# A change to a kernel

A Trainium2 kernel in raw Bass. Each change is traced through the code before it is run; then its result is given, and at the end why.

## The inputs

From the reference program:

~~~python
D_MODEL = 1024
BATCH = 1
SEQ = 256
DEPTH = 2
GRID_W = 64
CTX_LEN = 256
D_MIX = 1024
HEAD_DIM = 64
EPS = 1e-6
A_GROUPS = 4
A_WIDTH = A_GROUPS * HEAD_DIM
CHUNK = 128
B_HEADS = 8
B_KV_HEADS = 2
B_GROUP = B_HEADS // B_KV_HEADS
B_WIDTH = B_HEADS * HEAD_DIM
B_KV_WIDTH = B_KV_HEADS * HEAD_DIM
Q_BLOCK = 128
ATTN_SCALE = HEAD_DIM ** -0.5
ROPE_THETA = 10000.0
HALF_ROT = HEAD_DIM // 2
ROPE_FREQS = HALF_ROT // 2
C_HEADS = 4
C_WIDTH = C_HEADS * HEAD_DIM
M_CHUNK = 128
F_BIAS_LO = 3.0
F_BIAS_HI = 6.0
SPLIT_SIZES = (A_WIDTH, A_WIDTH, A_WIDTH,
               B_WIDTH, B_KV_WIDTH, B_KV_WIDTH, B_WIDTH,
               C_WIDTH, C_WIDTH, C_WIDTH, C_WIDTH, C_WIDTH, 4 * C_HEADS)
D_IN = 3 * A_WIDTH + 2 * B_WIDTH + 2 * B_KV_WIDTH + 5 * C_WIDTH + 4 * C_HEADS
N_MIXERS = 2
N_A_LAYERS = (DEPTH + 1) // 2
N_B_LAYERS = DEPTH // 2
ATTN_SCALE_2 = HEAD_DIM ** -0.5
A_DILATED = ((128, 1), (512, 4), (2048, 16))
A_N_GROUPS = 3
B_HEADS_2 = D_MODEL // HEAD_DIM
def setup_inputs(seed=0):
    out = dict(first_inputs(seed))
    for name, value in second_inputs(seed + 1).items():
        if name != "x":
            out[name + "_2"] = value
    return out
def setup_inputs(seed=0):
    import zlib
    import numpy as np
    out = dict(_drawn_inputs(seed))
    spreads = {}
    factors = {'b_ada': 4.506,
     'g_norm': 5.502,
     'b_s': 8.0,
     'g_q': 8.0,
     'g_k': 8.0,
     'g_head': 8.0,
     'norm_mix_2': 8.0,
     'norm_ffn_2': 4.813,
     'rel_bias_2': 4.696,
     'a_q_norm_2': 8.0,
     'a_k_norm_2': 8.0,
     'b_f_bias_2': 8.0,
     'b_q_norm_2': 8.0,
     'b_k_norm_2': 8.0,
     'router_group_b_2': 7.751,
     'router_expert_b_2': 8.0}
    for name, (base, spread) in spreads.items():
        noise = np.random.default_rng([zlib.crc32(name.encode()), seed]).standard_normal(out[name].shape)
        drawn = base * np.exp(spread * noise) if base else spread * noise
        out[name] = __import__('jax').numpy.asarray(drawn.astype(out[name].dtype))
    for name, factor in factors.items():
        out[name] = (out[name] * factor).astype(out[name].dtype)
    return out
~~~

## The kernel

This version passes the check below. Parts that the changes do not touch are left out, as marked.

~~~python
from contextlib import ExitStack
import numpy as np
import concourse.bass as bass
from concourse import mybir
F32 = mybir.dt.float32
F32R = mybir.dt.float32r
ALU = mybir.AluOpType
ACT = mybir.ActivationFunctionType
AX = mybir.AxisListType
D = 1024
KB = D // 128
T = 4
LAT = (2, 3)
# ... lines 14 to 19 left out
D_IN = 3344
AU, AV, AZ, BQ, BK, BV, BZ, CQ, CK, CV, CO, CZ, CG = 0, 256, 512, 768, 1280, 1408, 1536, 2048, 2304, 2560, 2816, 3072, 3328
RING = 6
SLOT = 2048
GELU = 0.7978845608028654
N_EXP = 16
CONV = 3
FF = 256
PLACES = ((0,), (0, 1), (1,), (1,))
EXPERTS = [(s, e) for e in range(4) for s in (1, 0, 2, 3)]
MOE_UNITS = [(x, t) for x, (s, _) in enumerate(EXPERTS) for t in PLACES[s]]
MOE_ITEMS = [(0, 0), (0, 1)] + [it for x in range(1, N_EXP) for it in ((x, 0), (x, 1), (x - 1, 2))] + [(N_EXP - 1, 2)]
R_HOT, R_G16, R_LOGITS = 72, 192, 256
CHUNKS = [(3072, 3344), (1024, 1536), (512, 1024), (0, 512), (2048, 2560), (2560, 3072), (1536, 2048)]
CTX_LAST = [(3328, 3344), (1280, 1536), None, None, (2304, 2560), (2560, 2816), None]
# ... lines 35 to 38 left out
NK = 1230
# ... lines 40 to 51 stand in the diff
    return [(a, b, ([f for x, y, f in EVICT_BY if x <= a and b <= y] + [ACT.Copy])[0]) for a, b in zip(cuts, cuts[1:])]
def max_steps(group):
    t0, blocks, _ = group
    return [(t, a) for t in range(2) for a in range(2)] if blocks == 4 else [(None, a) for a in range(2)]
def ring_items():
    items = []
    def chunk(kind, layer, lo, hi):
        for half in range(2):
            items.append((kind, layer, lo, hi, half))
# ... lines 61 to 63 left out
    for n in range(len(CHUNKS)):
# ... lines 65 to 68 left out
        if n + 1 < len(CHUNKS):
            items.append(("win", 0, *CHUNKS[n + 1], 1))
    for c in MODS_DURING[0]:
# ... lines 72 to 77 stand in the diff
            chunk(kind, layer, c * 512, c * 512 + 512)
    for c in MODS_DURING[1]:
# ... lines 80 to 82 left out
    for half in range(2):
        for g in range(3):
# ... lines 85 to 93 stand in the diff
    items.append(("moe", 0))
# ... lines 95 to 100 stand in the diff
    items.append(("moe", 1))
    return items
def build(nc, A, out):
    es = ExitStack()
    with es:
        def sb(name, cols, rows=128):
# ... lines 107 to 113 left out
        XT = sb("XT", KB * 512).rearrange("p (k n) -> p k n", k=KB)
        p_at = nc.sbuf_base
        Pf = sb("P", T * D_IN)
        P = Pf.rearrange("p (t d) -> p t d", t=T)
        q_at = nc.sbuf_base
# ... lines 119 to 123 left out
        acc_at = nc.sbuf_base
        acc = sb("acc", 4 * 512).rearrange("p (a s n) -> p a s n", a=2, s=2)
        def split(name, cols, at):
# ... lines 127 to 133 stand in the diff
        GR = GRf.rearrange("p (s d) -> p s d", s=2)
# ... lines 135 to 141 left out
        M1 = sb("M1", 96).rearrange("p (l s j) -> p l s j", l=2, s=2)
        M2 = sb("M2", 96).rearrange("p (l j) -> p l j", l=2)
        A1 = sb("A1", 32).rearrange("p (l s j) -> p l s j", l=2, s=2)
# ... lines 145 to 158 left out
        pt_at = nc.sbuf_base
# ... lines 160 to 171 stand in the diff
        YP = split("YP", 2 * KB * 256, xt_at).rearrange("p (s k n) -> p s k n", s=2, k=KB)
        PH = split("PH", 12288, p_at)
        OH = split("OH", 2048, x_at)
        ps = es.enter_context(nc.psum_tensor("ps", [128, 4096], F32))[:, :]
        hankel = nc.dram_tensor("hankel", [2, 3, 48, HANKEL], F32).ap()
        def bank(b, lo=0, hi=512):
            return ps[:, b * 512 + lo:b * 512 + hi]
# ... lines 179 to 205 left out
        def S(name):
            if name not in sem:
                sem[name] = es.enter_context(nc.semaphore(name))
            return sem[name]
# ... lines 210 to 213 left out
        for name in ("const_in", "rows_in", "rows_late", "x_in", "oh_in", "chain_dve", "chain_act", "pe_freed", "dve_freed",
                     "vec_T", "vec_cols", "silu_e", "silu_done", "ada_sums", "ada_cols", "mods_done",
                     "sq_sum", "xs", "xs_T", "xt_act", "xt_dve", "proj", "evict", "a2d", "d2a", "p2d", "d2p",
                     "p2a", "a2p", "row_scores", "row_max", "row_sum", "row_log", "max_rows", "max_T", "shift_rows", "scores", "probs",
# ... lines 218 to 224 stand in the diff
        class Count:
            def __init__(self):
                self.n = {}
            def up(self, name, k=1):
                self.n[name] = self.n.get(name, 0) + k
                return self.n[name]
# ... lines 231 to 233 left out
        for it in items:
            flat += [it + item for item in MOE_ITEMS] if it[0] == "moe" else [it]
        index = {}
        for n, it in enumerate(flat):
            index[it] = n
        def slot(n):
            return ring[:, (n % RING) * SLOT:(n % RING + 1) * SLOT]
        def item_ready(eng, n):
            eng.wait_ge(full[n % RING], 16 * fills[n])
        fills, per_slot = [], [0] * RING
        for n, it in enumerate(flat):
            per_slot[n % RING] += 2 if it[0] == "moe" and it[3] < 2 else 1
            fills.append(per_slot[n % RING])
        def dma_item(sp, n):
# ... lines 248 to 252 left out
            else:
                kind, layer, lo, hi, half = it
                w = A[{"ada": "w_ada", "ada2": "w_ada_2", "win": "w_in", "wout": "w_out", "awin": "a_w_in_2",
                       "awout": "a_w_out_2", "bwin": "b_w_in_2", "bwout": "b_w_out_2"}[kind]]
                src = w[layer, half * 512:half * 512 + 512, lo:hi].rearrange("(k p) n -> p k n", p=128)
# ... lines 258 to 264 stand in the diff
                ada_items += 1
# ... lines 266 to 271 left out
            first = len(it) < 5 or it[4] == 0
# ... lines 273 to 281 stand in the diff
                    units_at[n] = units
# ... lines 283 to 323 left out
        def wout_block(q):
# ... lines 325 to 331 stand in the diff
            if 2 <= kb < 6:
# ... lines 333 to 450 left out
        def block_weights(kind, l, chunks, k, n):
            lo = chunks[n][1]
            it = index[(kind, l, lo, lo + 512, k // 4)]
# ... lines 454 to 466 stand in the diff
        SHIFT1 = [split(f"SHIFT1_{n}", 512, p_at + 4 * (2 * n * D_IN + AV)) for n in range(2)]
# ... lines 468 to 478 left out
        def dilated_chunks(half):
            out_ = []
            for g in range(3):
                lo = g * 3072 + half * 512
                out_ += [("q", lo, DQT[:, 4 * g:4 * g + 4, :]), ("k", lo + 1024, DKT[:, 4 * g:4 * g + 4, :]),
                         ("v", lo + 2048, DV[:, :, g])]
            return out_
        def forget_chunks():
            return [(kind, 1024 * a + 512 * h, (FQT[:, 4 * h:4 * h + 4, :], FKT[:, 4 * h:4 * h + 4, :],
                                                 FV[:, :, h, 64:1088].rearrange("p t (h n) -> p t h n", h=8)[:, :, :, 0:64])[a])
                    for a, kind in enumerate("qkv") for h in range(2)]
# ... lines 490 to 712 left out
        def dve_block2(dve, c, invert_rstd, link, to, tt, ts, from_act, from_pe, ada_ops, ada_cols, pending, mods, norm, row_max, split_max, columns_of, out_proj, v):
# ... lines 714 to 730 left out
            def qkv(item_kind, chunks, first, mod=None, beside={}):
# ... lines 732 to 736 left out
                for n in range(len(chunks) + 1):
                    if before in ("q", "k"):
                        for t in range(2):
                            dve.wait_ge(S("evict"), c.up("evict"))
# ... lines 741 to 747 left out
                    if n == len(chunks):
# ... lines 749 to 755 stand in the diff
# ... lines 756 to 765 left out
                    if mod and n % 3 == 2:
                        for _ in ops:
# ... lines 768 to 774 stand in the diff
# ... lines 775 to 783 left out
            def moe(i):
# ... lines 785 to 901 left out
# ... lines 902 to 909 stand in the diff
                    tt(YG[:, place, cols], bank(4 + 2 * place + n), GR[:, 0, cols], ALU.mult).then_inc(S("yg"), 1)
                for x, (s, e) in enumerate(EXPERTS):
                    us = [(t, 2 * (x % 2) + t, unit_moe(i, x, t)) for t in PLACES[s]]
# ... lines 913 to 959 left out
            def finals(p, b):
                dve.wait_ge(S("pv"), c.at("pv"))
# ... lines 962 to 969 stand in the diff
                    tt(lo, w, hi.bitcast(F32), ALU.subtract).then_inc(S("wo_lo_dve"), 1)
                def pair_low(p):
                    o, hi, lo = pair_hi_lo(p)
                    dve.wait_ge(S("o_hi"), p + 1)
                    tt(lo, o, hi.bitcast(F32), ALU.subtract).then_inc(S("o_lo"), 1)
# ... lines 975 to 1011 left out
                for _ in ops:
# ... lines 1013 to 1020 stand in the diff
# ... lines 1021 to 1055 left out
                out_of(7)
# ... lines 1057 to 1063 stand in the diff
            moe(0)
            norm(LAT, lambda s: A2[:, 1, 0, :], lambda s: M2[:, 1, 0:8], dst=XR)
            entrance("bwin", forget_chunks(), 18, 2)
            dve.wait_ge(S("evict"), c.up("evict", 2))
# ... lines 1068 to 1074 left out
            def sums_of_log_sigmoid():
                dve.wait_ge(S("cums"), 1)
                link(v.tensor_copy(CUM, bank(6, 384, 416).rearrange("p (t h) -> p t h", t=2)))
                link(v.memset(NCUM.bitcast(F32), 0.0))
# ... lines 1079 to 1085 stand in the diff
        def pe_block2(pe, c, mm, tp, keep_warm, ada, norm_by_tile, unit, project, from_dve, head, max_rows_transposed, row_bank, gate_rows, out_proj, gate_sets):
# ... lines 1087 to 1091 left out
            def qkv(item_kind, chunks, first, x, mod=False, beside={}):
# ... lines 1093 to 1097 left out
                for n in range(len(chunks)):
                    us = [c.up("proj") - 1 for _ in range(2)]
                    pe.wait_ge(S("evict"), us[1] - 3)
                    for k in range(8):
# ... lines 1102 to 1106 left out
                        for t in range(2):
                            ins = passes(bank(us[t] % 4), lambda s: tokens[n][t][:, s, k],
                                         lambda s: b[:, s], k == 0, k == 7)
                            if k == 7:
                                ins.then_inc(S("proj"), 1)
                        if k < 7:
                            ins.then_inc(S("b_used"), 1)
                        if k == 2 and n in beside:
                            beside[n]()
                        if k == 5 and before in ("q", "k"):
                            pe.wait_ge(S("o_used"), c.at("o_used"))
                            from_dve()
                            pe.wait_ge(S("a2p"), c.at("a2p"))
                            for t in range(2):
                                for a in range(4):
                                    ins = tp(bank(4 + t, 128 * a, 128 * a + 128),
# ... lines 1123 to 1130 stand in the diff
            def out_part(kind, g_col, pairs_ready):
                us = [(c.up("outp") - 1, t, n) for t in LAT for n in range(2)]
# ... lines 1133 to 1518 left out
                           for z in (ST, VWf[:, 0:260], VWf[:, 260:520])]
# ... lines 1520 to 1525 stand in the diff
# ... lines 1526 to 1531 left out
            pool.dma_start(hankel.rearrange("a g c j -> c (a g) j"),
                           Qf[0:48, 0:6 * HANKEL].rearrange("c (g j) -> c g j", g=6)).then_inc(S("hk_out"), 16)
            pool.wait_ge(S("hk_out"), 16)
            chained = 1
            def high(q):
# ... lines 1537 to 1540 left out
                if q >= 4:
                    name, value = win_block_used(q - 4)
                    pool.wait_ge(S(name), value)
# ... lines 1544 to 1546 left out
            for q in range(56):
                if q < 55:
                    high(q + 1)
# ... lines 1550 to 1556 stand in the diff
                        at = 16 * d + 4 * j
# ... lines 1558 to 1564 stand in the diff
                            item_ready(pool, it)
                        if q >= 4:
                            name, value = wout_block_used(q - 4)
                            pool.wait_ge(S(name), value)
# ... lines 1569 to 1571 left out
                        nc.gpsimd.tensor_tensor(lo, w, hi.bitcast(F32), ALU.subtract).then_inc(S("wout_lo"), 1)
            pool_block2(pool)
        @block.scalar
        def _(act):
# ... lines 1576 to 1608 left out
            def first_rows():
                for t in range(T):
                    act.wait_ge(S(f"x_in_{t}"), 16)
                    link(s_.activation(XS[:, t, :], X[:, t, :], ACT.Square, accum_out=ss[:, t:t + 1]))
                s_.activation(rstd, ss, ACT.Sqrt, scale=1.0 / D, bias=eps).then_inc(S("a2d"), 1)
                from_dve()
                for t in range(T):
                    s_.activation(XS[:, t, :], X[:, t, :], ACT.Identity, scale=rstd[:, t:t + 1]
                                  ).then_inc(S("xs"), 1)
            def normalized_rows(tiles):
                roots_ready()
                for t in tiles:
                    act.wait_ge(S("x_tile"), c.up("x_tile"))
                    link(s_.activation(XS[:, t, :], X[:, t, :], ACT.Square, accum_out=ss[:, t:t + 1]))
                    s_.activation(rstd[:, t:t + 1], ss[:, t:t + 1], ACT.Sqrt, scale=1.0 / D, bias=eps
                                  ).then_inc(S("a2d"), 1)
                    from_dve()
                    s_.activation(XS[:, t, :], X[:, t, :], ACT.Identity, scale=rstd[:, t:t + 1]
                                  ).then_inc(S("xs"), 1)
# ... lines 1628 to 1642 left out
            def norm(tiles, scale, shift, mods=0, dst=None):
                normalized_rows(tiles)
                if mods:
                    act.wait_ge(S("mods_done"), mods)
                transposed_rows(tiles, scale, shift, dst)
# ... lines 1648 to 1650 left out
            def transposed_block(k, tiles, scale, shift, dst=None):
                act.wait_ge(S("xs_T"), c.up("xs_T", 2) - 1)
                for s in ((0, 1) if len(tiles) == 4 else (0,)):
                    lo, hi = (256, 512) if s == 0 else (0, 256)
# ... lines 1655 to 1669 stand in the diff
                    if k + 2 < KB:
                        transposed_block(k + 2, range(T), scale, shift)
                    high(k)
                    high(k + 1)
            def evict(dst, src):
                u = c.up("evict") - 1
                act.wait_ge(S("proj"), u + 1)
                s_.activation(dst, src(bank(u % 4)), ACT.Copy).then_inc(S("evict"), 1)
            def from_dve():
                act.wait_ge(S("d2a"), c.up("d2a"))
            def tanh(dst, src, scale=0.5):
                s_.activation(dst, src, ACT.Tanh, scale=scale).then_inc(S("a2d"), 1)
# ... lines 1682 to 1684 left out
            def post(l, ci, L):
                if ci == 0:
                    from_dve()
                    link(s_.activation(BB[:, 0:32], BB[:, 0:32], ACT.Exp, scale=-1.0))
                    s_.activation(BB[:, 0:32], BB[:, 0:32], ACT.Ln, bias=ones[:, 0:1]).then_inc(S("a2d"), 1)
                elif ci == 2:
                    rstd_small(hr, hs, HD)
                elif ci == 4:
                    rstd_small(lnv, lnv, HD)
# ... lines 1694 to 1710 left out
            def attention_block1(l, logs):
# ... lines 1712 to 1724 left out
                for u in range(units):
# ... lines 1726 to 1731 left out
# ... lines 1732 to 1757 stand in the diff
# ... lines 1758 to 1762 left out
                act.wait_ge(S("evict"), c.at("evict"))
                attention_block1(l, [(q, h) for q in range(8) if q % 4 >= 2 or l == 0 for h in range(4)])
                for n in range(len(mlstm_units(l))):
                    act.wait_ge(S("z_T"), 8 * l + n + 1)
                    if n >= 2:
                        act.wait_ge(S("num"), 8 * l + n - 1)
                    s_.activation(E[:, n % 2, 0:512], bank(4 + n % 2), ACT.Copy).then_inc(S("z_T_sb"), 1)
# ... lines 1770 to 1794 left out
        def _(dve):
# ... lines 1796 to 1848 left out
            def ada(kind, l, ch):
                for _ in ada_ops(kind, l, ch):
                    pass
                ada_cols()
                a = c.up("ada") - 1
                pending.append((kind, l, ch, a, bank(6 + a % 2, 0, 8)))
            def ada_cols():
                if pending:
                    kind, l, ch, a, b = pending.pop()
                    dve.wait_ge(S("ada_cols"), a + 1)
                    src = b.rearrange("p (s j) -> p s j", s=2)
                    if kind == "ada":
                        link(tt(M1[:, l, :, 4 * ch:4 * ch + 4], src,
                                rows(VB[:, l * 24 + 4 * ch:l * 24 + 4 * ch + 4], 2), ALU.add))
                    else:
                        link(tt(M2[:, l, 4 * ch:4 * ch + 4], src[:, 0, :],
                                VD[:, l * 48 + 4 * ch:l * 48 + 4 * ch + 4], ALU.add))
# ... lines 1866 to 1894 left out
            def norm(tiles, scale, shift, dst=None):
                for k in range(1, KB, 2):
                    transposed_block(k, tiles, scale, shift, dst)
            def transposed_block(k, tiles, scale, shift, dst=None):
                dve.wait_ge(S("xs_T"), c.up("xs_T", 2))
                for s in ((0, 1) if len(tiles) == 4 else (0,)):
                    lo, hi = (256, 512) if s == 0 else (0, 256)
# ... lines 1902 to 1910 stand in the diff
                low(0)
                low(1)
                for k in (2, 4, 6):
                    if k + 2 < KB:
                        transposed_block(k + 3, range(T), scale, shift)
                    low(k)
                    low(k + 1)
# ... lines 1918 to 1981 left out
            def post(l, ci, L):
                if ci == 0:
                    gates(l)
                elif ci == 2:
                    qk_norm(l)
                elif ci == 4:
                    layer_norm_v(L)
                elif ci == 5:
                    link(ts(P[:, :, CK:CV], P[:, :, CK:CV], 0.125))
                    for t in range(T):
                        link(v.tensor_copy(VX[:, t, :, 0:64], P[:, t, CV:CO].rearrange("p (h d) -> p h d", h=4)))
                        link(v.memset(VX[:, t, :, 64:65], 1.0))
# ... lines 1994 to 2008 left out
            def columns_of(kind, l, ch, b):
                pending.append((kind, l, ch, c.up("ada") - 1, b))
                ada_cols()
            def attention_block1(l, gate_exponents):
                groups, chunks, steps = GROUPS[l], MODS_DURING[l], row_steps(l)
                ops = (op for ch in chunks for op in ada_ops("ada2", 0, ch))
# ... lines 2015 to 2034 left out
                    to("o_used", v.tensor_copy(P[:, t0:t0 + 2, BQ + 256 * kv:BQ + 256 * kv + 256],
                                               bank(4).rearrange("p (t n) -> p t n", t=2)))
# ... lines 2037 to 2099 left out
            def block1(l):
                def sums_and_gated_values(L):
# ... lines 2102 to 2118 left out
                    from_pe()
# ... lines 2120 to 2129 stand in the diff
                    units = 4 if (l == 0 or CTX_LAST[k]) else 2
# ... lines 2131 to 2136 left out
                    dve.wait_ge(S("evict"), c.up("evict", units))
# ... lines 2138 to 2221 left out
                to("d2p", tt(y, y, x3, ALU.mult))
# ... lines 2223 to 2228 stand in the diff
                return ps[:, 1024 * (n % 2):1024 * (n % 2) + 1024].rearrange("p (r c) -> p r c", r=2)[:, :, 0:2 * width] \
# ... lines 2230 to 2312 left out
        def _(pe):
# ... lines 2314 to 2327 left out
            def ada(sides, to=None):
                a, n = c.up("ada") - 1, c.up("ada_dve")
                pe.wait_ge(S("dve_freed"), 2 * n)
                to = bank(6 + a % 2, 0, 8) if to is None else to
                for s in range(sides):
                    for j in range(4):
                        ins = mm(to[:, 4 * s + j:4 * s + j + 1], acc[:, n % 2, n // 2 % 2, 128 * j:128 * j + 128],
                                 ones[:, 0:1], start=True, stop=True)
                ins.then_inc(S("ada_cols"), 1)
# ... lines 2337 to 2357 left out
            def norm(tiles, blocks=range(KB)):
                for k in blocks:
                    for t in tiles:
                        if k == 0:
                            pe.wait_ge(S("xs"), c.up("xs"))
                        ins = tp(bank(k, 128 * t, 128 * t + 128), XS[:, t, 128 * k:128 * k + 128])
                    ins.then_inc(S("xs_T"), 1)
                if k == KB - 1:
                    c.up("xt_act", 4)
# ... lines 2367 to 2373 stand in the diff
                    for k in blocks:
# ... lines 2375 to 2389 left out
                transposes(tiles[-1], range(KB))
# ... lines 2391 to 2398 stand in the diff
                    pe.wait_ge(S("evict"), u - 3)
                fill(bank(u % 4)).then_inc(S("proj"), 1)
            def project(b, t, its, lo, hi, width, kk=4, lhs=lambda kb, t: XT[:, kb, 128 * t:128 * t + 128], blocks=range(KB)):
                for half, n in enumerate(its):
                    item_ready(pe, n)
                    w = slot(n)[:, 0:kk * width].rearrange("p (k n) -> p k n", k=kk)
                    for k in range(kk):
                        if half * kk + k not in blocks:
                            continue
# ... lines 2408 to 2435 stand in the diff
                return slice(64 * i, 64 * i + 64)
# ... lines 2437 to 2631 left out
            def block1(l):
                L = list(range(T)) if l == 0 else list(LAT)
                n = len(L)
                pe.wait_ge(S("mods_done"), l + 1)
# ... lines 2636 to 2642 stand in the diff
# ... lines 2643 to 2655 left out
                def largest():
                    from_dve()
# ... lines 2658 to 2680 stand in the diff
                        from_dve()
# ... lines 2682 to 2767 left out
        for half, at in ((0, s // 64), (1, s % 64)):
# ... lines 2769 to 2813 left out
~~~

## The check

Each version is built for the chip and then run in the instruction-level simulator with its race detector on. The run must end, and the outputs must be finite and agree with the reference within bounds. A version can fail by a data race, a semaphore race, a deadlock, NaN or inf, wrong values, a read of memory that it has not written, or a refusal by the build. The simulator fills memory that was never written with NaN and refuses most reads of bytes that still belong to an earlier tile. The race detector takes semaphore waits and drains, with what follows from them, as order. Queue order serves between TensorE's matmuls and transposes, except in the row-tile case below; on another engine it does not order a compute instruction's write after an earlier compute instruction's read, whatever the distance. It also counts as data races, when nothing orders them, two engines on one PSUM bank and 32-partition quadrant, reads included; two matmuls from different row tiles of one tiling mode into one bank and quadrant; and two Pool instructions in which different Q7 cores both read or both write the same 16 partitions, the cores being counted from each operand's start partition. A wait on an engine's compute instruction covers its earlier compute instructions. Most reads of SBUF or PSUM bytes last written under another tensor's name are refused, padding included.

## Change 1, to the kernel above

~~~diff
--- before.py
+++ after.py
@@ -40,12 +40,16 @@
 HANKEL = 384
 DILATION = ((128, 1), (512, 4), (2048, 16))
 MODS_BEHIND = ({0: (('ada', 0, 4), ('ada', 0, 5)), 1: (('ada', 1, 0),), 2: (('ada', 1, 1), ('ada', 1, 2)), 3: (('ada', 1, 3),), 4: (('ada', 1, 4), ('ada', 1, 5))},
-               {0: (('ada2', 0, 3),), 1: (('ada2', 0, 4),), 2: (('ada2', 0, 5),), 3: (('ada2', 0, 6),), 4: (('ada2', 0, 7),), 5: (('ada2', 0, 8),), 6: (('ada2', 0, 9),)})
-MODS_DURING = ((0, 1, 2), (10, 11))
+               {1: (('ada2', 0, 4),), 2: (('ada2', 0, 5),), 4: (('ada2', 0, 6),), 5: (('ada2', 0, 7),)})
+MODS_DURING = ((0, 1, 2), (8, 9))
+MODS_OUT = ((3,), ())
+MODS_DILATED = ((((0, 10), (0, 11), (1, 0)), ((1, 1), (1, 6), (1, 7))), (((1, 2), (1, 3), (1, 4)), ((1, 5), (1, 8), (1, 9))))
+MODS_FORGET = ((1, 10), (1, 11))
 GROUPS = ([(2, 4, 0), (2, 4, 1), (0, 2, 0), (0, 2, 1)], [(2, 4, 0), (2, 4, 1)])
 UNITS_BLOCK1 = 20
 OUTPUTS_BLOCK1 = 6
 SIDE_CHUNK = (6, 5)
+SIDE_BLOCKS = ((1, 3, 5), (4, 5, 6))
 EVICT_BY = ((0, 512, ACT.Gelu_apprx_tanh), (512, 768, ACT.Silu), (1536, 2048, ACT.Silu), (2816, 3072, ACT.Sigmoid), (3072, 3328, ACT.Silu))
 def evict_parts(lo, hi):
     cuts = sorted({lo, hi} | {x for a, b, _ in EVICT_BY for x in (a, b) if lo < x < hi})
@@ -72,6 +76,8 @@
         chunk("ada2", 0, c * 512, c * 512 + 512)
     for n in range(2):
         chunk("wout", 0, n * 512, n * 512 + 512)
+    for c in MODS_OUT[0]:
+        chunk("ada2", 0, c * 512, c * 512 + 512)
     for n, (lo, hi) in enumerate(CHUNKS):
         chunk("win", 1, lo, hi)
         for kind, layer, c in MODS_BEHIND[1].get(n, ()):
@@ -85,9 +91,10 @@
             for part in range(3):
                 lo = g * 3072 + part * 1024 + half * 512
                 chunk("awin", 0, lo, lo + 512)
-            chunk("ada2", 1, (6 * half + g) * 512, (6 * half + g) * 512 + 512)
-        for c in range(6 * half + 3, 6 * half + 6):
-            chunk("ada2", 1, c * 512, c * 512 + 512)
+            l, c = MODS_DILATED[half][0][g]
+            chunk("ada2", l, c * 512, c * 512 + 512)
+        for l, c in MODS_DILATED[half][1]:
+            chunk("ada2", l, c * 512, c * 512 + 512)
     for half in range(2):
         for n in range(2):
             items.append(("awout", 0, n * 512, n * 512 + 512, half))
@@ -95,6 +102,9 @@
     items.append(("bwf", 0))
     for c in range(6):
         chunk("bwin", 0, c * 512, c * 512 + 512)
+        if c % 3 == 2:
+            l, m = MODS_FORGET[c // 3]
+            chunk("ada2", l, m * 512, m * 512 + 512)
     for half in range(2):
         for n in range(2):
             items.append(("bwout", 0, n * 512, n * 512 + 512, half))
@@ -127,7 +137,7 @@
             return nc.alloc_sbuf_tensor_at(name, [128, cols], F32R, offset=at)[:, :]
         WP = split("WP", CONV * 2 * SLOT, p_at).rearrange("p (c s n) -> p c s n", c=CONV, s=2)
         XP = split("XP", 2 * KB * 256, q_at).rearrange("p (s k n) -> p s k n", s=2, k=KB)
-        OWH = split("OWH", 2048, acc_at).rearrange("p (c n) -> p c n", c=4)
+        OWH = [split(f"OWH_{n}", 512, p_at + 4 * (t * D_IN + at)) for n, (t, at) in enumerate(((2, AV), (3, AV), (2, CK), (3, CK)))]
         HP = split("HP", 2 * 1024, acc_at).rearrange("p (s n) -> p s n", s=2)
         gr_at = nc.sbuf_base
         GRf = sb("GR", 2 * D)
@@ -160,12 +170,15 @@
         PTf = sb("PT", 2 * 768)
         PT = PTf.rearrange("p (a n) -> p a n", a=2)
         VX = sb("VX", 16 * 65).rearrange("p (t h n) -> p t h n", t=4, h=4)
+        vw_at = nc.sbuf_base
         VWf = sb("VW", 8 * 65)
         VW = VWf.rearrange("p (d h n) -> p d h n", d=2, h=4)
         ST = sb("ST", 4 * 65)
         WB = [split(f"WB_{i}", 2048, at).rearrange("p (c s n) -> p c s n", c=2, s=2)
               for i, at in enumerate((gr_at, pt_at + 4 * 1024))]
         WH = split("WH", 4 * 512, gr_at).rearrange("p (c n) -> p c n", c=4)
+        WH1 = [split(f"WH1_{i}", 512, at) for i, at in
+               enumerate((q_at + 4 * 4096, q_at + 4 * 4608, pt_at + 4 * 1024, vw_at))]
         WL = split("WL", RING * SLOT, ring_at).rearrange("p (c n) -> p c n", c=RING)
         XH = split("XH", KB * 512, q_at).rearrange("p (k n) -> p k n", k=KB)
         XL = split("XL", KB * 512, xt_at).rearrange("p (k n) -> p k n", k=KB)
@@ -218,7 +231,7 @@
                      "pv", "o_used", "xs_hi", "xs_lo", "w0_hi", "w0_lo", "rounded", "wout_lo", "wout_used", "y_gated", "yq_hi", "yo_lo", "gate_rows", "gate_rows_sb", "yT", "yT_act", "yT_dve", "outp", "out_first", "wo_hi", "wo_lo", "wo_lo_dve", "o_hi", "o_lo", "hk_ps", "hk_sb", "hk_out", "hk_in",
                      "moe_gu", "moe_exp", "moe_hid", "moe_T", "moe_hT", "w_hi", "w_lo", "w_used", "h_lo", "x_hi", "x_lo",
                      "out_done", "chain_pool", "gf_in", "rel_in", "moe_dve", "vec_in", "ada_used", "ada_rows_sb", "ada_sums_done", "ada_cols0", "x_in_0", "x_in_1", "x_in_2", "x_in_3",
-                     "zm_exp", "b_hi", "b_lo", "b_used", "y_hi", "y_lo", "gains", "xt_hi", "xt_lo", "win_lo", "win_used",
+                     "win_hi", "zm_exp", "b_hi", "b_lo", "b_used", "y_hi", "y_lo", "gains", "xt_hi", "xt_lo", "win_lo", "win_used",
                      "groups", "perm_T", "perm_T_sb", "px", "px_act", "px_dve", "lf_abs", "lf_ln", "lf", "cums", "cums_sb", "x_tile", "gained", "moe_y", "yg", "y_rows", "logits_T", "logits_sb",
                      "args_exp", "vw", "kv", "states", "qk", "z", "z_T", "z_T_sb", "from_state", "inter", "num", "num_used"):
             S(name)
@@ -258,7 +271,7 @@
                 dst = slot(n)[:, 0:4 * (hi - lo)].rearrange("p (k n) -> p k n", k=4)
             sp.dma_start(dst, src).then_inc(s, 16)
         released, units, outs, dve_items, ada_items, mixed = [], 0, 0, 0, 0, 0
-        units_at = {}
+        units_at, win_units = {}, [[], []]
         for n, it in enumerate(flat):
             kind = it[0]
             if kind == "ada":
@@ -273,9 +286,9 @@
             if kind == "win":
                 if first:
                     units += T if it[1] == 0 or CTX_LAST[CHUNKS.index(it[2:4])] else 2
-                    if it[1] == 0:
-                        released.append(("win_used", 7 * CHUNKS.index(it[2:4]) + 4))
-                        continue
+                    win_units[it[1]].append(units)
+                    released.append(("win_used", 7 * (7 * it[1] + CHUNKS.index(it[2:4])) + 4))
+                    continue
             elif kind in ("awin", "bwin"):
                 if first:
                     units += 2
@@ -325,7 +338,7 @@
             n, k = q // 8, q % 8
             it = index[("wout", 0, n * 512, n * 512 + 512, k // 4)]
             cols = slice(512 * (k % 4), 512 * (k % 4) + 512)
-            return it, slot(it)[:, cols], OWH[:, q % 4], WL[:, it % RING, cols]
+            return it, slot(it)[:, cols], OWH[q % 4], WL[:, it % RING, cols]
         def wout_block_used(q):
             return ("outp", T) if q == 7 else ("wout_used", q + (q < 7))
         def y_parts(kb):
@@ -454,13 +467,14 @@
             return slot(it)[:, 512 * (k % 4):512 * (k % 4) + 512], it
         rounded = split("rounded", 400, p_at + 4 * 12672)
         def win_block(q):
-            lo, hi = CHUNKS[q // 8]
-            w, k = hi - lo, q % 8
-            it = index[("win", 0, lo, hi, k // 4)]
+            l, n, k = q // 56, q // 8 % 7, q % 8
+            lo, hi = CHUNKS[n]
+            w = hi - lo
+            it = index[("win", l, lo, hi, k // 4)]
             cols = slice((k % 4) * w, (k % 4) * w + w)
-            return it, slot(it)[:, cols], WH[:, q % 4, 0:w], WL[:, it % RING, cols]
+            return it, slot(it)[:, cols], (WH1[q % 4] if l else WH[:, q % 4])[:, 0:w], WL[:, it % RING, cols]
         def win_block_used(q):
-            return ("win_used", 7 * (q // 8) + q % 8 + 1) if q % 8 < 7 else ("proj", T * (q // 8 + 1))
+            return ("win_used", 7 * (q // 8) + q % 8 + 1) if q % 8 < 7 else ("proj", win_units[q // 56][q // 8 % 7])
         jrev = rounded[:, 0:128]
         ident_r, causal, both = rounded[:, 0:128], [rounded[:, 128:256], rounded[:, 256:384]], rounded[:, 384:400]
         PB = [Ef[:, 0:1024], PTf[:, 0:1024]]
@@ -749,7 +763,7 @@
                         assert before == "v"
                         break
                     if mod and n % 3 == 2:
-                        ops = ada_ops("ada2", 1, mod[n // 3])
+                        ops = ada_ops("ada2", *mod[n // 3])
                     low(n, 4)
                     low(n, 5)
                     if before in ("q", "k"):
@@ -768,7 +782,8 @@
                             pass
                         ada_cols()
                         a = c.up("ada") - 1
-                        pending.append(("ada2", 1, mod[n // 3], a, bank(6 + a % 2, 0, 8) if n < 8 else bank(5, 0, 8)))
+                        pending.append(("ada2", *mod[n // 3], a, bank(7, 8 * (n // 3), 8 * (n // 3) + 8) if item_kind == "bwin"
+                                        else bank(6 + a % 2, 0, 8) if n < 8 else bank(5, 0, 8)))
                     before = chunks[n][0]
             def first_max(mx, hot, x, w):
                 link(v.reduce_max(mx, x, AX.X))
@@ -902,8 +917,8 @@
                 link(ts(GT, bank(7, 0, 32), 0.5))
                 low(2)
                 if i == 0:
-                    for n in range(3):
-                        columns_of("ada2", 1, 9 + n, bank(6, 256 + 8 * n, 264 + 8 * n))
+                    for n, (l, ch) in enumerate(MODS_DILATED[1][1]):
+                        columns_of("ada2", l, ch, bank(6, 256 + 8 * n, 264 + 8 * n))
                     mods("ada2", 1)
                 def gated(place, n):
                     cols = slice(512 * n, 512 * n + 512)
@@ -962,8 +977,8 @@
                 link(v.reciprocal(RINV2, b[:, 256:512]))
                 to("o_used", tt(O[:, p, :], b[:, 0:256], RINV2, ALU.mult))
             def dilated_attention(half):
-                chunks = range(6 * half + 3, 6 * half + 6)
-                ops = (op for ch in chunks for op in ada_ops("ada2", 1, ch))
+                chunks = MODS_DILATED[half][1]
+                ops = (op for l, ch in chunks for op in ada_ops("ada2", l, ch))
                 def out_low(q):
                     _, w, hi, lo = out_block("awout", q)
                     dve.wait_ge(S("wo_hi"), q + 1)
@@ -1013,8 +1028,8 @@
                     pass
                 if half == 0:
                     dve.wait_ge(S("ada_cols"), c.at("ada") + 3)
-                    for n, ch in enumerate(chunks):
-                        columns_of("ada2", 1, ch, bank(6, 8 * n, 8 * n + 8))
+                    for n, (l, ch) in enumerate(chunks):
+                        columns_of("ada2", l, ch, bank(6, 8 * n, 8 * n + 8))
             def first_inverted(t):
                 if t == 2:
                     invert_rstd([2])
@@ -1057,7 +1072,7 @@
             norm(LAT, lambda s: A2[:, 0, 0, :], lambda s: M2[:, 0, 0:8], dst=XR)
             entrance("awin", dilated_chunks(0), 0, 1)
             for half in range(2):
-                qkv("awin", dilated_chunks(half), 9 * half, range(6 * half, 6 * half + 3))
+                qkv("awin", dilated_chunks(half), 9 * half, MODS_DILATED[half][0])
                 dilated_attention(half)
             shift_logits()
             out_proj(LAT, lambda t: 0, first_inverted)
@@ -1079,7 +1094,8 @@
                 cums = bank(6, 0, 384)[0:16, :]
                 link(v.tensor_copy(NCUM[0:16, :], cums))
                 to("cums_sb", tt(NCUM[32:48, :], cums, NCUM[0:16, :].bitcast(F32), ALU.subtract))
-            qkv("bwin", forget_chunks(), 18, beside={0: log_sigmoid, 2: sums_of_log_sigmoid})
+            qkv("bwin", forget_chunks(), 18, MODS_FORGET, beside={0: log_sigmoid, 2: sums_of_log_sigmoid})
+            ada_cols()
             forget_attention()
             out_proj(LAT, lambda t: 0, first_inverted)
             moe(1)
@@ -1123,8 +1139,10 @@
                                              PTf[:, 512 * t + 128 * a:512 * t + 128 * a + 128])
                                 ins.then_inc(S("p2a"), 1)
                             c.up("a2p", 2)
-                        if k == 5 and mod and n in (4, 7):
+                        if k == 5 and mod and n in (4, 7) and item_kind == "awin":
                             ada(1)
+                        if k == 7 and n in (4, 5) and item_kind == "bwin":
+                            ada(1, bank(7, 8 * n - 32, 8 * n - 24))
                     before = chunks[n][0]
                 pe.wait_ge(S("evict"), c.at("proj"))
                 pe.wait_ge(S("a2p"), c.at("a2p"))
@@ -1520,6 +1538,9 @@
         def products_of_keys(j):
             return bank(4 + j, 0, 260).rearrange("p (d a n) -> p d a n", d=2, a=2) if j < 2 else \
                 ps[:, 2048:3072].rearrange("p (d c) -> p d c", d=2)[:, :, 260:390].rearrange("p d (a n) -> p d a n", a=2)
+        def chunk_tiles(l, n):
+            cols = [CHUNKS[n] if l == 0 or t in LAT else CTX_LAST[n] for t in range(T)]
+            return [(t, r) for t, r in enumerate(cols) if r]
         YB = [AU, AU + 128, BQ, BQ + 128, BQ + 256, BQ + 384, CO, CO + 128]
         @block.gpsimd
         def _(pool):
@@ -1550,7 +1571,14 @@
                 pool.wait_ge(S("chain_pool"), chained - (q < 55))
                 _, w, hi, lo = win_block(q)
                 nc.gpsimd.tensor_tensor(lo, w, hi.bitcast(F32), ALU.subtract).then_inc(S("win_lo"), 1)
+            def second_layer_low(q):
+                pool.wait_ge(S("win_hi"), q - 55)
+                _, w, hi, lo = win_block(q)
+                nc.gpsimd.tensor_tensor(lo, w, hi.bitcast(F32), ALU.subtract).then_inc(S("win_lo"), 1)
             for l in range(2):
+                if l == 1:
+                    for q in range(56, 112):
+                        second_layer_low(q)
                 pool.wait_ge(S("args_exp"), l + 1)
                 for j in range(3):
                     for d in range(2):
@@ -1558,7 +1586,8 @@
                         nc.gpsimd.tensor_tensor(VWS[j][:, d], VX[:, tile_of(j, d)], bc(wk[:, at:at + 4], 65), ALU.mult
                                                 ).then_inc(S("vw"), 1)
                 if l == 0:
-                    pool.wait_ge(S("ada_cols"), 3)
+                    pool.wait_ge(S("o_used"), 4)
+                    pool.wait_ge(S("kv"), 1)
                     for q in range(16):
                         it, w, hi, lo = wout_block(q)
                         if q % 4 == 0:
@@ -1655,15 +1684,15 @@
                     ins = s_.activation(XT[:, k, lo:hi] if dst is None else dst[:, k, :], bank(k, lo, hi), ACT.Identity,
                                         scale=scale(s)[:, k:k + 1], bias=shift(s)[:, k:k + 1])
                 ins.then_inc(S("xt_act"), 1)
-            def first_layer_rows(scale, shift):
+            def split_rows(l, scale, shift):
                 def high(k):
-                    act.wait_ge(S("xt_act" if k % 2 == 0 else "xt_dve"), k // 2 + 1)
+                    act.wait_ge(S("xt_act" if k % 2 == 0 else "xt_dve"), 4 * l + k // 2 + 1)
                     s_.activation(XH[:, k], XT[:, k], ACT.Copy).then_inc(S("xt_hi"), 1)
-                first_rows()
-                act.wait_ge(S("mods_done"), 1)
+                act.wait_ge(S("mods_done"), l + 1)
                 transposed_block(0, range(T), scale, shift)
                 transposed_block(2, range(T), scale, shift)
-                act.wait_ge(S("hk_out"), 16)
+                if l == 0:
+                    act.wait_ge(S("hk_out"), 16)
                 high(0)
                 high(1)
                 for k in (2, 4, 6):
@@ -1732,26 +1761,47 @@
                     for q, h in logs[each * u:each * u + each]:
                         z = ZM[:, q, 128 * h:128 * h + 128]
                         s_.activation(z, z, ACT.Exp, bias=NMT[:, 4 * q + h:4 * q + h + 1]).then_inc(S("zm_exp"), 1)
+            def second_layer_high(n, k):
+                if n == len(CHUNKS):
+                    return
+                q = 56 + 8 * n + k
+                it, w, hi, _ = win_block(q)
+                if k % 4 == 0:
+                    item_ready(act, it)
+                if q >= 60:
+                    name, value = win_block_used(q - 4)
+                    act.wait_ge(S(name), value)
+                s_.activation(hi, w, ACT.Copy).then_inc(S("win_hi"), 1)
             def block1(l):
                 L = list(range(T)) if l == 0 else list(LAT)
                 if l == 0:
                     act.wait_ge(S("const_in"), 16)
-                if l == 0:
-                    first_layer_rows(lambda s: A1[:, 0, s, :], lambda s: M1[:, 0, s, 0:8])
+                    first_rows()
                 else:
-                    norm(range(T), lambda s: A1[:, l, s, :], lambda s: M1[:, l, s, 0:8], mods=l + 1)
+                    act.wait_ge(S("num"), 8)
+                    for k in range(4):
+                        second_layer_high(0, k)
+                    normalized_rows(range(T))
+                split_rows(l, lambda s: A1[:, l, s, :], lambda s: M1[:, l, s, 0:8])
                 for k, (lo, hi) in enumerate(CHUNKS):
+                    if l == 1:
+                        for kk in range(4, 8):
+                            second_layer_high(k, kk)
+                        if k > 0:
+                            post(l, k - 1, L)
+                        for kk in range(3):
+                            second_layer_high(k + 1, kk)
                     for f in {f for _, _, f in evict_parts(lo, hi)} - {ACT.Copy}:
                         link(s_.activation(warm, eps, f))
-                    for t in range(T):
-                        rng = (lo, hi) if (t >= 2 or l == 0) else CTX_LAST[k]
-                        if rng:
-                            u = c.up("evict") - 1
-                            act.wait_ge(S("proj"), u + 1)
-                            for a, b, f in evict_parts(*rng):
-                                ins = s_.activation(P[:, t, a:b], bank(u % 4, a - rng[0], b - rng[0]), f)
-                            ins.then_inc(S("evict"), 1)
-                    if k < 6:
+                    for n, (t, rng) in enumerate(chunk_tiles(l, k)):
+                        u = c.up("evict") - 1
+                        act.wait_ge(S("proj"), u + 1)
+                        for a, b, f in evict_parts(*rng):
+                            ins = s_.activation(P[:, t, a:b], bank(u % 4, a - rng[0], b - rng[0]), f)
+                        ins.then_inc(S("evict"), 1)
+                        if l == 1 and n == 0:
+                            second_layer_high(k + 1, 3)
+                    if k < 6 and l == 0:
                         post(l, k, L)
                 for a in range(4):
                     evict(QT[:, a, L[0] * 128:512], lambda b: b[:, L[0] * 128:512])
@@ -1902,9 +1952,9 @@
                     ins = v.tensor_scalar(XT[:, k, lo:hi] if dst is None else dst[:, k, :], bank(k, lo, hi), scale(s)[:, k:k + 1],
                                           shift(s)[:, k:k + 1], ALU.mult, ALU.add)
                 ins.then_inc(S("xt_dve"), 1)
-            def first_layer_rows(scale, shift):
+            def split_rows(l, scale, shift):
                 def low(k):
-                    dve.wait_ge(S("xt_hi"), k + 1)
+                    dve.wait_ge(S("xt_hi"), 8 * l + k + 1)
                     tt(XL[:, k], XT[:, k], XH[:, k].bitcast(F32), ALU.subtract).then_inc(S("xt_lo"), 1)
                 transposed_block(1, range(T), scale, shift)
                 transposed_block(3, range(T), scale, shift)
@@ -2120,10 +2170,7 @@
                     link(v.tensor_copy(ZA, bank(4, 192, 224)))
                     link(v.tensor_copy(MX, ZA))
                 L = list(range(T)) if l == 0 else list(LAT)
-                if l == 0:
-                    first_layer_rows(lambda s: A1[:, 0, s, :], lambda s: M1[:, 0, s, 0:8])
-                else:
-                    norm(range(T), lambda s: A1[:, l, s, :], lambda s: M1[:, l, s, 0:8])
+                split_rows(l, lambda s: A1[:, l, s, :], lambda s: M1[:, l, s, 0:8])
                 for k, (lo, hi) in enumerate(CHUNKS):
                     for kind, layer, ch in MODS_BEHIND[l].get(k, ()) if l == 1 else ():
                         ada(kind, layer, ch)
@@ -2223,6 +2270,8 @@
                 if l == 0:
                     for kb in range(4, 8):
                         low(kb)
+                    for ch in MODS_OUT[0]:
+                        ada("ada2", 0, ch)
                 out_proj(L, lambda t: 0 if t >= 2 else 1, twice_inverted if l == 1 else None, l == 0)
                 c.up("evict", 14)
             def by_half(n, width):
@@ -2367,7 +2416,7 @@
                     c.up("xt_dve", 4)
                     pe.wait_ge(S("xt_act"), 2)
                     pe.wait_ge(S("xt_dve"), 2)
-            def norm_by_tile(tiles, before_sum=0, before_last=0, before_chunks=0):
+            def norm_by_tile(tiles, before_sum=0, before_last=0, before_chunks=0, banks=KB):
                 complete = c.up("x_tile", len(tiles))
                 last = 128 * tiles[-1]
                 def warm_blocks(blocks):
@@ -2391,8 +2440,8 @@
                 if before_chunks:
                     pe.wait_ge(S("xt_act"), c.at("xt_act") + 1)
                     keep_warm(before_chunks, 0)
-                pe.wait_ge(S("xt_act"), c.up("xt_act", 4))
-                pe.wait_ge(S("xt_dve"), c.up("xt_dve", 4))
+                for name in ("xt_act", "xt_dve"):
+                    pe.wait_ge(S(name), c.up(name, 4) - (KB - banks) // 2)
             def unit(fill):
                 u = c.up("proj") - 1
                 if u >= 4:
@@ -2408,28 +2457,27 @@
                         ins = mm(b[:, 0:hi - lo], lhs(half * kk + k, t), w[:, k, lo:hi],
                                  start=(half == 0 and k == 0), stop=(half == len(its) - 1 and k == kk - 1))
                 return ins
-            def project_split(n, behind):
-                w = CHUNKS[n][1] - CHUNKS[n][0]
-                us = [c.up("proj") - 1 for _ in range(T)]
+            def project_split(l, n, behind):
+                parts = [(c.up("proj") - 1, t, r) for t, r in chunk_tiles(l, n)]
                 for k in range(KB):
-                    q = 8 * n + k
+                    q = 56 * l + 8 * n + k
                     _, _, hi, lo = win_block(q)
                     if n == 0:
-                        pe.wait_ge(S("xt_lo"), k + 1)
+                        pe.wait_ge(S("xt_lo"), 8 * l + k + 1)
                     pe.wait_ge(S("win_lo"), q + 1)
-                    for t in range(T):
-                        if k == 0 and us[t] >= 4:
-                            pe.wait_ge(S("evict"), us[t] - 3)
-                        b, cols = bank(us[t] % 4, 0, w), slice(128 * t, 128 * t + 128)
-                        mm(b, XH[:, k, cols], hi, start=(k == 0), stop=False)
-                        mm(b, XH[:, k, cols], lo, start=False, stop=False)
-                        ins = mm(b, XL[:, k, cols], hi, start=False, stop=(k == KB - 1))
+                    for u, t, r in parts:
+                        if k == 0 and u >= 4:
+                            pe.wait_ge(S("evict"), u - 3)
+                        b, cols, w = bank(u % 4, 0, r[1] - r[0]), slice(128 * t, 128 * t + 128), slice(r[0] - CHUNKS[n][0], r[1] - CHUNKS[n][0])
+                        mm(b, XH[:, k, cols], hi[:, w], start=(k == 0), stop=False)
+                        mm(b, XH[:, k, cols], lo[:, w], start=False, stop=False)
+                        ins = mm(b, XL[:, k, cols], hi[:, w], start=False, stop=(k == KB - 1))
                         if k == KB - 1:
                             ins.then_inc(S("proj"), 1)
                     if k < KB - 1:
                         ins.then_inc(S("win_used"), 1)
-                    if n == SIDE_CHUNK[0] and k in (1, 3, 5):
-                        behind[k // 2]()
+                    if n == SIDE_CHUNK[l] and k in SIDE_BLOCKS[l]:
+                        behind[SIDE_BLOCKS[l].index(k)]()
             def from_dve(n=1):
                 pe.wait_ge(S("d2p"), c.up("d2p", n))
             def head(i):
@@ -2636,7 +2684,7 @@
                 if l == 0:
                     norm(range(T), range(6, KB))
                 else:
-                    norm_by_tile(range(T), before_last=5, before_chunks=3)
+                    norm_by_tile(range(T), before_last=5, before_chunks=3, banks=4)
                 def sums_and_groups():
                     from_dve()
                     for d in range(2):
@@ -2658,23 +2706,13 @@
                     tp(bank(4, 192, 224), zmax.to_broadcast([32, 128])).then_inc(S("p2d"), 1)
                 behind = (sums_and_groups, columns_and_mixed_values, largest)
                 for k, (lo, hi) in enumerate(CHUNKS):
-                    its = [index[("win", l, lo, hi, h)] for h in range(2)]
-                    if l == 0:
-                        project_split(k, behind)
-                    for t in range(T) if l == 1 else ():
-                        r = (lo, hi) if (l == 0 or t >= 2) else CTX_LAST[k]
-                        if r:
-                            unit(lambda b: project(b, t, its, r[0] - lo, r[1] - lo, hi - lo))
-                        if k == SIDE_CHUNK[1] and t >= 1:
-                            behind[t - 1]()
+                    project_split(l, k, behind)
                     if l == 0:
                         if k > 1:
                             ada_row_cols([it[1:] for it in MODS_BEHIND[0][k - 2]])
                         for it in MODS_BEHIND[0].get(k, ()):
                             ada_rows(*it[1:])
-                    if l == 1 and k > 0:
-                        ada(1)
-                    if l == 1 and k == 6:
+                    for _ in (MODS_OUT[0] if k == 0 else MODS_BEHIND[1].get(k - 1, ())) if l == 1 else ():
                         ada(1)
                 def rows_of_z(n_, q):
                     if n_ >= 2:
~~~

### Trace

1. Hunks in order.
- Tables: `MODS_BEHIND[1]` keeps chunks 4 to 7. `MODS_DURING[1]` becomes (8, 9). `MODS_OUT`, `MODS_DILATED`, `MODS_FORGET` and `SIDE_BLOCKS` are new.
- `ring_items`: the ada2 chunks move.
- `OWH` leaves `acc` for four pieces of P. `WH1` is four new aliases.
- Semaphore `win_hi` is added.
- `released` and `win_units` cover layer 1. `win_block` and `win_block_used` take q up to 111.
- DVE `qkv`, `moe` and `dilated_attention` take (layer, chunk) pairs. For bwin the columns go to bank 7.
- PE `qkv` gets two `ada(1, bank(7, ...))` calls for bwin.
- `chunk_tiles` is new. Pool gets `second_layer_low` and new waits before wout.
- ACT and DVE get `split_rows(l)`, ACT gets `second_layer_high`, and `post` moves for layer 1.
- DVE calls `ada("ada2", 0, 3)` before `out_proj`.
- PE gets `banks=4`, `project_split(l, ...)` and a new `ada(1)` loop.

2. Is every ada2 chunk still computed once?
- Layer 0 gets 0 to 2, 3 (out), 4 to 7 (behind), 8 and 9 (during), and 10 and 11 (dilated half 0).
- Layer 1 gets 0, 1, 6, 7 in half 0, then 2, 3, 4, 5, 8, 9 in half 1, then 10 and 11 in bwin. That is twelve each.
- The norm before the dilated part reads `M2[:, 0, 0:8]` and `A2[:, 0, 0]`, which come from early chunks.
- `mods("ada2", 1)` in `moe(0)` now runs before layer-1 chunks 10 and 11 exist. These are M2 columns 40 to 48, the last gate. The body of `mods` is left out. If it reads all 48 columns, it reads unwritten memory. The same holds for `mods("ada2", 0)` and its chunks 10 and 11.

3. Do the PE and DVE `ada` counts match in block1, layer 1?
- PE issues one call at k=0 (`MODS_OUT`) and one after k=2, 3, 5 and 6, five in all.
- DVE issues one in the layer-0 tail and one at each of k=1, 2, 4 and 5, also five.
- At k=2 DVE runs `ada(5)`, whose `ada_cols()` waits for the PE call after chunk 2. PE needs `dve_freed` from chunk 4's ops, already issued at k=1, so there is no cycle.
- The earlier scheme had the same lag of one chunk. The side-chunk handshakes at n=5 come at k=4, 5, 6 and depend on DVE lines that are left out.

4. Do the `win_used` and `proj` counts agree?
- Each chunk gives 7 `win_used` increments. For q=60 the wait is on q-4=56: `7*7+0+1`=50, the first increment of layer 1.
- For q%8=7 the wait is `win_units[1][n]`, the running `units`, which is meant to equal the `proj` count. The lines that add the other units (for example the 14 after each layer) are left out.
- The release value `7*(7+n)+4` follows k=3 of chunk n, the last user of half 0.
- The PE wait on `win_lo` q+1 implies Pool's read of the slot, which follows ACT's `win_hi`, so ACT's read of `w` is covered too.
- Pool writes `lo` in place over `w` after `win_hi` q-55, so the read comes before the write.

5. Can ACT deadlock in chunk k of layer 1?
- highs 4 to 7 wait for `win_used` of blocks 0 to 3. PE block 0 needs evicts u-3 from earlier units, which ACT has already issued.
- `high(k+1, 0..2)` waits for blocks 4 to 6 of chunk k. These need `win_lo`, and in chunk 0 `xt_lo`, plus the `behind` calls at n=5.
- `high(k+1, 3)` waits for `proj` at the end of the chunk and sits after the first evict. That order is consistent.
- `post(l, k-1)` with ci=0 does `from_dve`. DVE `gates` follows `evict` of chunk 0, which is done.
- At k=5, `post(4)` precedes the highs that wait on blocks 4 to 6. The `behind` calls sit after k=4, 5, 6. `win_used` for k=5 needs `behind[0]` done, which needs DVE, which needs ACT's `post(4)`. That was already issued.
- Whether `behind[1]` needs an ACT step placed later cannot be seen. ACT's `post` has no branch for ci=5.
- The skipped ci=6 matches `k < 6`, since `post(k-1)` covers 0 to 5.

6. Where do the `WH1` aliases lie?
- XH occupies q_at to q_at+4·4096. WH1_0 and WH1_1 follow it at 4096 to 5120 floats, where the owning lines are left out.
- WH1_2 starts at pt_at+1024 floats, which is PT columns 1024 to 1536. WH1_3 covers the first 512 floats of VW.
- The first write is guarded by `act.wait_ge(S("num"), 8)`. `normalized_rows` writes XS afterwards, and `x_tile` waits come later still. So the WH1 writes happen while layer 0's `out_proj` may run.
- If layer-0 tail buffers such as those of y_parts live at q_at+4096 or beyond, a race follows. The ACT's own earlier tail waits are left out.
- In layer 1, PT is used by `behind` or by DVE `qk_norm` in unknown ranges. `PB` uses `PTf[:, 0:1024]` only, which fits the offset chosen.
- VW may be zeroed once and rely on staying zero. After WH1_3 those bytes carry another name. The reader lines are left out.

7. Is XH safe in layer 1?
- ACT writes XH[:, k] after `xt_act` or `xt_dve` at 4l+k//2+1. Layer 0 makes 4 increments each, so the offset holds. `xt_hi` and `xt_lo` offsets of 8 hold as well.
- DVE writes XL over XT in place after `xt_hi`.
- Earlier users of Q were finished through the `x_tile` chain.

8. Does `banks=4` expose a PSUM race?
- PE waits for `xt_act` and `xt_dve` at c-2, so blocks 0 to 3 are read. Chunk 0 writes banks u%4, which are 0 to 3. This closes.
- Banks 4 to 7 are first touched after `xt_lo` for k=7, which follows `xt_hi` and hence all transposed blocks. The `ada(1)` after chunk 0 writes bank 6 or 7 after that point.

9. Is `OWH` in P safe?
- AV columns 256 to 768 and CK columns 2304 to 2816 of tiles 2 and 3 are overwritten after `o_used` 4 and `kv` 1.
- The AV range includes AZ (512 to 768), the silu gate. The CK range includes CV, which was copied into VX earlier.
- DVE's gating read of AZ must precede `o_used` 4. `sums_and_gated_values` runs in the side chunk before attention, so a wait on DVE's later instruction covers it.
- CK readers on PE are covered by `kv`, if the key transposes come earlier.
- With `OUTPUTS_BLOCK1` = 6, layer 0 gives 4 `o_used` increments, so 4 is the last of the layer.
- Layer-1 evicts rewrite P under its own name before it is read, after `outp`.

10. Is bank 7 safe during bwin?
- PE writes columns 0 to 8 at n=4, k=7 and columns 8 to 16 at n=5, k=7. DVE reads the first set in `ada_cols()` at n=5, after the ops of chunk 11.
- PE's second write waits on `dve_freed` 2n from those ops. DVE's `ada_cols()` read of bank 7 comes after the ops in DVE order.
- So PE's write to bank 7 at n=5 and DVE's read of bank 7 columns 0 to 8 both follow the ops. The PE wait does not cover the later read.
- Could `win`-style waits cover it? At n=5 DVE does the `low(n, ...)` calls, and the printed order puts `for _ in ops: pass; ada_cols()` at the end of the trip. PE's k=7 needs only `b_lo`, from lows that precede it or lie in left-out lines 756 to 765, also before it.
- No semaphore raised after that read reaches PE before the write.
- The Trainium skill, page "PSUM — Partial Sum Buffer", states that two engines on one bank and quadrant collide even on disjoint columns.
- In awin the banks alternate through `6 + a % 2`, and PE's call lags DVE by two chunks, so that case differs.
- Could the pending entry be popped earlier? Only `ada_cols` pops it, and `sums_of_log_sigmoid` does not call it. `ada_ops` is left out, and it could call `ada_cols` itself.

11. Weighing. The counts and deadlock checks close on the printed lines. The bank-7 pair at n=5 is unordered by any printed wait, and it holds on every schedule for the detector. The `WH1` and `OWH` aliases come earlier in the run and would also show as races or foreign-name reads, but they rest on unseen lines. The forecast is a data race.

Verdict before the run: it fails with a data race (chance of passing: 35 in 100).

### Result

The version failed with a data race.

~~~text
PsumBankConflict: PSUM bank conflict (core 0): DVE READ(ps) and the earlier PE WRITE(ps) both use PSUM bank 7, partitions 0-31, and nothing orders them: the earlier instruction is PE instruction #5377 and engine DVE is only synchronized with PE instructions through #5349.
Prior Instruction I-13775 :  PE Matmult out=[dt.float32@ps_set+3595:[[4096, 128], [1, 1]]] in=[dt.float32@K_set+768:[[1230, 128], [1, 1]], dt.float32@acc_set+384:[[2048, 128], [1, 128]]] start_tensor_calc=True stop_tensor_calc=True tile_size=(128, 128) tile_position=(0, 0)  update:S[ada_cols]++1
Current Instruction I-6818 : DVE TensorTensor wait:S[ada_cols]>=23 out=[dt.float32@M2_set+88:[[96, 128], [1, 4]]] in=[dt.float32@ps_set+3584:[[4096, 128], [1, 4]], dt.float32@VD_set+88:[[96, 128], [1, 4]]] op=AluOpType.add  update:S[chain_dve]++1
~~~

## Trying a fix

Trace step 10 found it: DVE reads `ps_set+3584`, chunk 10's columns (`M2_set+88`), while PE's matmul at `+3595` writes chunk 11's. A repair must put that read before the ops that raise PE's `dve_freed` count. The trailing read of chunk 11 gets a `d2p` handshake, since no printed wait orders it before PE's later bank-7 writes.

~~~diff
--- before.py
+++ after.py
@@ -764,4 +764,6 @@
                         break
                     if mod and n % 3 == 2:
+                        if item_kind == "bwin":
+                            ada_cols()
                         ops = ada_ops("ada2", *mod[n // 3])
                     low(n, 4)
@@ -1097,4 +1099,5 @@
             qkv("bwin", forget_chunks(), 18, MODS_FORGET, beside={0: log_sigmoid, 2: sums_of_log_sigmoid})
             ada_cols()
+            to("d2p", v.tensor_copy(M2[:, 1, 44:48], M2[:, 1, 44:48]))
             forget_attention()
             out_proj(LAT, lambda t: 0, first_inverted)
@@ -1145,4 +1148,6 @@
                             ada(1, bank(7, 8 * n - 32, 8 * n - 24))
                     before = chunks[n][0]
+                if item_kind == "bwin":
+                    from_dve()
                 pe.wait_ge(S("evict"), c.at("proj"))
                 pe.wait_ge(S("a2p"), c.at("a2p"))
~~~

PE's second `ada` waits for chunk 11's ops, which now follow the read of chunk 10. The earlier wait needs only PE's chunk 4, whose lows likely precede it, so no cycle is expected. The added copy raises `d2p` once and PE takes it once. The new risks are a `d2p` count consumed in left-out lines and a later fault in attention or `moe(1)` that this stop hid. Chance of passing: 73 in 100.

The patched version passed the check.

The run held all three hunks together and ended without a fault or a deadlock; the patched version was not run on a chip. Reading chunk 10 before the ops cures the reported fault: `from_dve()` comes after PE's second `ada` and cannot order that write. The word "must" above is too strict: another free bank for chunk 11, or another wait that orders the read against the write, would also do. The self-copy and `from_dve()` add order: their need rests on left-out attention lines, so it is not proven. PE's work after the loop now waits for the read of chunk 11. All of the change is kept.

## Why change 1 failed

The rule comes from the check and from the Trainium skill, "PSUM — Partial Sum Buffer": two engines must be ordered per bank and quadrant, even on disjoint columns. Before the change `qkv("bwin", ...)` had no mod chunks; for awin, `6 + a % 2` and `bank(5, 0, 8)` send PE's next write to another bank. On a chip, an overlap in time would raise a collision error and can corrupt the read (not run).

The trace in hindsight. Step 10 decided it and named the pair in the message. One detail there is false: "columns 0 to 8 … columns 8 to 16". `ada(1, …)` writes four columns, 0 to 4 and 8 to 12, and DVE reads 0 to 4.

The first result settles step 10's doubt: `ada_ops` does not pop the pending entry ahead of the `dve_freed` value that PE awaits. The patched version keeps the `mods` order (step 2) and the `WH1` and `OWH` aliases (steps 6, 9), so the check does not object to them.

Step 6 has a false detail: "`x_tile` waits come later still". In `normalized_rows` each `x_tile` wait precedes its tile's XS write; both follow the first `WH1` writes. Steps 2 to 6, 9, the last claim of step 7 and the `b_lo` and `dve_freed` claims in step 10 rested on left-out lines.

To carry over. When a change puts two successive matmul results into one PSUM bank and quadrant, even in different columns, check that waits order the other engine's read of the first result against PE's second write, before it or after it. A wait by PE on something that the reader raised before its read does not put the write after that read.
